# Expert-value stage: a new split between gathered and dense columns, with the SBUF layout of its row buffers and coefficient halves moved to match

A Trainium2 kernel in raw Bass, reviewed for correctness before it was run.

## The reference

~~~python
import math
import jax, jax.numpy as jnp
from jax import lax
import numpy as np
D_MODEL = 2048
BATCH = 1
SEQ = 256
DEPTH = 1
HEAD_DIM = 128
N_HEADS = D_MODEL // HEAD_DIM
MIX_W = N_HEADS * HEAD_DIM
A_HEADS = 3 * N_HEADS // 8
C_HEADS = N_HEADS // 4
B_HEADS = N_HEADS - A_HEADS - C_HEADS
A_W = A_HEADS * HEAD_DIM
B_W = B_HEADS * HEAD_DIM
C_W = C_HEADS * HEAD_DIM
DIL_PATTERNS = ((128, 1), (512, 4), (2048, 16))
BAND_BLK = 128
NSA_KV = 2
NSA_GROUP = B_HEADS // NSA_KV
KV_W = NSA_KV * HEAD_DIM
CMP_LEN = 32
CMP_STRIDE = 16
SLC_LEN = 64
SLC_TOPN = 8
NSA_WINDOW = 512
FORCE = 1e4
MOBA_BLK = 256
MOBA_TOPK = 3
GATHER_QBLK = 16
REL_BUCKETS = 32
REL_MAX_DIST = 1024
PEER_HEADS = 8
PEER_NKEYS = 128
PEER_EXPERTS = PEER_NKEYS * PEER_NKEYS
PEER_DQ = 256
PEER_TOPK = 16
PEER_TOKBLK = 128
PLE_DIM = 256
EPS = 1e-6
PROJ_SPLITS = (A_W, A_W, A_W, B_W, KV_W, KV_W, KV_W, KV_W, KV_W, KV_W, 3 * B_HEADS, C_W, C_W, C_W)
PROJ_COLS = sum(PROJ_SPLITS)
PROJ_BOUNDS = tuple(int(c) for c in np.cumsum(PROJ_SPLITS)[:-1])
kernel_name = 'hybrid_dilated_nsa_moba_peer'
def rmsnorm(x, g):
    x32 = x.astype(jnp.float32)
    y = x32 * lax.rsqrt(jnp.mean(x32 * x32, axis=-1, keepdims=True) + EPS)
    return (y * g.astype(jnp.float32)).astype(x.dtype)
def rel_bucket(dist):
    exact = REL_BUCKETS // 2
    d = jnp.maximum(dist, 0)
    logd = jnp.log(jnp.maximum(d, 1).astype(jnp.float32) / exact)
    large = exact + (logd / math.log(REL_MAX_DIST / exact) * (REL_BUCKETS - exact)).astype(jnp.int32)
    large = jnp.clip(large, exact, REL_BUCKETS - 1)
    return jnp.where(d < exact, d, large)
def masked_softmax(s, mask):
    s = jnp.where(mask, s.astype(jnp.float32), -jnp.inf)
    m = jnp.max(s, axis=-1, keepdims=True)
    m = jnp.where(jnp.isfinite(m), m, 0.0)
    e = jnp.exp(s - m)
    z = jnp.sum(e, axis=-1, keepdims=True)
    zs = jnp.where(z > 0, z, 1.0)
    p = e / zs
    lse = jnp.where(z > 0, m + jnp.log(zs), -jnp.inf)
    return p, lse[..., 0]
def merge_partials(outs, lses):
    w = jax.nn.softmax(jnp.stack(lses, axis=0), axis=0)
    o = jnp.sum(w[..., None] * jnp.stack(outs, axis=0).astype(jnp.float32), axis=0)
    return o.astype(outs[0].dtype)
def banded_attention(q, k, v, n_back, dist_scale, bias_tab):
    n, l, h, hd = q.shape
    blk = BAND_BLK
    nb = l // blk
    npv = -(-n_back // blk)
    w = (npv + 1) * blk
    pad = ((0, 0), (npv * blk, 0), (0, 0), (0, 0))
    kb = jnp.pad(k, pad).reshape(n, nb + npv, blk, h, hd)
    vb = jnp.pad(v, pad).reshape(n, nb + npv, blk, h, hd)
    kwin = jnp.concatenate([kb[:, j:j + nb] for j in range(npv + 1)], axis=2)
    vwin = jnp.concatenate([vb[:, j:j + nb] for j in range(npv + 1)], axis=2)
    qb = q.reshape(n, nb, blk, h, hd)
    s = jnp.einsum('nbqhd,nbkhd->nbhqk', qb, kwin).astype(jnp.float32) * (hd ** -0.5)
    dist = jnp.arange(blk)[:, None] - jnp.arange(w)[None, :] + npv * blk
    bias = bias_tab[rel_bucket(dist * dist_scale)].astype(jnp.float32)
    s = s + jnp.transpose(bias, (2, 0, 1))
    kpos = jnp.arange(nb)[:, None] * blk + jnp.arange(w)[None, :] - npv * blk
    mask = ((dist >= 0) & (dist <= n_back))[None, :, :] & (kpos >= 0)[:, None, :]
    p, lse = masked_softmax(s, mask[None, :, None])
    o = jnp.einsum('nbhqk,nbkhd->nbqhd', p.astype(v.dtype), vwin)
    return o.reshape(n, l, h, hd), jnp.transpose(lse, (0, 1, 3, 2)).reshape(n, l, h)
def dilated_attention(q, k, v, bias_tab):
    b, s, h, hd = q.shape
    outs, lses = [], []
    for window, dil in DIL_PATTERNS:
        l = s // dil
        lp = -(-l // BAND_BLK) * BAND_BLK
        def to_res(t):
            t = t.reshape(b, l, dil, h, hd).transpose(0, 2, 1, 3, 4).reshape(b * dil, l, h, hd)
            return jnp.pad(t, ((0, 0), (0, lp - l), (0, 0), (0, 0)))
        o, lse = banded_attention(to_res(q), to_res(k), to_res(v), window // dil, dil, bias_tab)
        outs.append(o[:, :l].reshape(b, dil, l, h, hd).transpose(0, 2, 1, 3, 4).reshape(b, s, h, hd))
        lses.append(lse[:, :l].reshape(b, dil, l, h).transpose(0, 2, 1, 3).reshape(b, s, h))
    return merge_partials(outs, lses)
def nsa_attention(q, kc, vc, ks, vs, kw, vw, gates, cmp_wk, cmp_wv, cmp_pos, bias_tab):
    b, s, h, hd = q.shape
    f32 = jnp.float32
    scale = hd ** -0.5
    pos = jnp.arange(s)
    qg = q.reshape(b, s, NSA_KV, NSA_GROUP, hd)
    ncmp = (s - CMP_LEN) // CMP_STRIDE + 1
    cidx = jnp.arange(ncmp)[:, None] * CMP_STRIDE + jnp.arange(CMP_LEN)[None, :]
    k_cmp = jnp.einsum('bnlgd,lde->bnge', kc[:, cidx] + cmp_pos[:, None, :], cmp_wk)
    v_cmp = jnp.einsum('bnlgd,lde->bnge', vc[:, cidx] + cmp_pos[:, None, :], cmp_wv)
    s_c = jnp.einsum('bqgrd,bngd->bgrqn', qg, k_cmp).astype(f32) * scale
    cend = jnp.arange(ncmp) * CMP_STRIDE + CMP_LEN - 1
    dist_c = pos[:, None] - cend[None, :]
    bias_c = bias_tab[rel_bucket(dist_c)].astype(f32).reshape(s, ncmp, NSA_KV, NSA_GROUP)
    s_c = s_c + bias_c.transpose(2, 3, 0, 1)
    p_c, _ = masked_softmax(s_c, dist_c >= 0)
    o_cmp = jnp.einsum('bgrqn,bngd->bqgrd', p_c.astype(vc.dtype), v_cmp).reshape(b, s, h, hd)
    nslc = s // SLC_LEN
    cstart = jnp.arange(ncmp) * CMP_STRIDE
    sstart = jnp.arange(nslc) * SLC_LEN
    cover = ((cstart[:, None] < sstart[None, :] + SLC_LEN)
             & (cstart[:, None] + CMP_LEN > sstart[None, :])).astype(f32)
    imp = jnp.einsum('bgrqn,nj->bgqj', p_c, cover)
    qblk = pos // SLC_LEN
    jb = jnp.arange(nslc)
    forced = (jb[None, :] == 0) | (jb[None, :] == qblk[:, None]) | (jb[None, :] == qblk[:, None] - 1)
    future = jb[None, :] > qblk[:, None]
    imp = jnp.where(forced, FORCE, jnp.where(future, -FORCE, imp))
    topn = min(SLC_TOPN, nslc)
    _, sel = lax.top_k(imp, topn)
    ksb = ks.transpose(0, 2, 1, 3).reshape(b, NSA_KV, nslc, SLC_LEN * hd)
    vsb = vs.transpose(0, 2, 1, 3).reshape(b, NSA_KV, nslc, SLC_LEN * hd)
    nq = s // GATHER_QBLK
    q_ch = qg.reshape(b, nq, GATHER_QBLK, NSA_KV, NSA_GROUP, hd).transpose(1, 0, 2, 3, 4, 5)
    sel_ch = sel.reshape(b, NSA_KV, nq, GATHER_QBLK, topn).transpose(2, 0, 1, 3, 4)
    tab = bias_tab.reshape(REL_BUCKETS, NSA_KV, NSA_GROUP)
    bi = jnp.arange(b)[:, None, None]
    gi = jnp.arange(NSA_KV)[None, :, None]
    kk_len = topn * SLC_LEN
    def sel_block(args):
        ci, qc, ic = args
        flat = ic.reshape(b, NSA_KV, GATHER_QBLK * topn)
        kk = ksb[bi, gi, flat].reshape(b, NSA_KV, GATHER_QBLK, kk_len, hd)
        vv = vsb[bi, gi, flat].reshape(b, NSA_KV, GATHER_QBLK, kk_len, hd)
        sc = jnp.einsum('bqgrd,bgqkd->bgrqk', qc, kk).astype(f32) * scale
        qpos = ci * GATHER_QBLK + jnp.arange(GATHER_QBLK)
        kpos = (ic[..., None] * SLC_LEN + jnp.arange(SLC_LEN)).reshape(b, NSA_KV, GATHER_QBLK, kk_len)
        dist = qpos[None, None, :, None] - kpos
        bias = tab[rel_bucket(dist), jnp.arange(NSA_KV)[None, :, None, None]].astype(f32)
        sc = sc + jnp.moveaxis(bias, -1, 2)
        p, _ = masked_softmax(sc, (dist >= 0)[:, :, None])
        return jnp.einsum('bgrqk,bgqkd->bqgrd', p.astype(vv.dtype), vv)
    o_sel = lax.map(sel_block, (jnp.arange(nq), q_ch, sel_ch))
    o_sel = o_sel.transpose(1, 0, 2, 3, 4, 5).reshape(b, s, h, hd)
    o_win, _ = banded_attention(q, jnp.repeat(kw, NSA_GROUP, axis=2), jnp.repeat(vw, NSA_GROUP, axis=2),
                                NSA_WINDOW - 1, 1, bias_tab)
    return gates[..., 0:1] * o_cmp + gates[..., 1:2] * o_sel + gates[..., 2:3] * o_win
def moba_attention(q, k, v, bias_tab):
    b, s, h, hd = q.shape
    f32 = jnp.float32
    scale = hd ** -0.5
    sp = -(-s // MOBA_BLK) * MOBA_BLK
    pad = ((0, 0), (0, sp - s), (0, 0), (0, 0))
    q, k, v = jnp.pad(q, pad), jnp.pad(k, pad), jnp.pad(v, pad)
    nblk = sp // MOBA_BLK
    qb = q.reshape(b, nblk, MOBA_BLK, h, hd)
    kb = k.reshape(b, nblk, MOBA_BLK, h, hd)
    vb = v.reshape(b, nblk, MOBA_BLK, h, hd)
    s_o = jnp.einsum('bnqhd,bnkhd->bnhqk', qb, kb).astype(f32) * scale
    dist_o = jnp.arange(MOBA_BLK)[:, None] - jnp.arange(MOBA_BLK)[None, :]
    s_o = s_o + jnp.transpose(bias_tab[rel_bucket(dist_o)].astype(f32), (2, 0, 1))
    p_o, lse_o = masked_softmax(s_o, dist_o >= 0)
    o_own = jnp.einsum('bnhqk,bnkhd->bnqhd', p_o.astype(v.dtype), vb).reshape(b, sp, h, hd)
    lse_own = jnp.transpose(lse_o, (0, 1, 3, 2)).reshape(b, sp, h)
    ntop = min(MOBA_TOPK, nblk - 1)
    if ntop == 0:
        return o_own[:, :s]
    kmean = jnp.mean(kb.astype(f32), axis=2)
    gate = jnp.einsum('bshd,bnhd->bhsn', q.astype(f32), kmean)
    qblk_all = jnp.arange(sp) // MOBA_BLK
    past = jnp.arange(nblk)[None, :] < qblk_all[:, None]
    gate = jnp.where(past, gate, -jnp.inf)
    _, sel = lax.top_k(gate, ntop)
    kbf = kb.transpose(0, 3, 1, 2, 4).reshape(b, h, nblk, MOBA_BLK * hd)
    vbf = vb.transpose(0, 3, 1, 2, 4).reshape(b, h, nblk, MOBA_BLK * hd)
    nq = sp // GATHER_QBLK
    q_ch = q.reshape(b, nq, GATHER_QBLK, h, hd).transpose(1, 0, 2, 3, 4)
    sel_ch = sel.reshape(b, h, nq, GATHER_QBLK, ntop).transpose(2, 0, 1, 3, 4)
    bi = jnp.arange(b)[:, None, None]
    hi = jnp.arange(h)[None, :, None]
    kk_len = ntop * MOBA_BLK
    def blk_fn(args):
        ci, qc, ic = args
        flat = ic.reshape(b, h, GATHER_QBLK * ntop)
        kk = kbf[bi, hi, flat].reshape(b, h, GATHER_QBLK, kk_len, hd)
        vv = vbf[bi, hi, flat].reshape(b, h, GATHER_QBLK, kk_len, hd)
        sc = jnp.einsum('bqhd,bhqkd->bhqk', qc, kk).astype(f32) * scale
        qpos = ci * GATHER_QBLK + jnp.arange(GATHER_QBLK)
        kpos = (ic[..., None] * MOBA_BLK + jnp.arange(MOBA_BLK)).reshape(b, h, GATHER_QBLK, kk_len)
        dist = qpos[None, None, :, None] - kpos
        sc = sc + bias_tab[rel_bucket(dist), jnp.arange(h)[None, :, None, None]].astype(f32)
        valid = ic < (qpos // MOBA_BLK)[None, None, :, None]
        p, lse = masked_softmax(sc, jnp.repeat(valid, MOBA_BLK, axis=-1))
        o = jnp.einsum('bhqk,bhqkd->bqhd', p.astype(vv.dtype), vv)
        return o, jnp.transpose(lse, (0, 2, 1))
    o_g, lse_g = lax.map(blk_fn, (jnp.arange(nq), q_ch, sel_ch))
    o_g = o_g.transpose(1, 0, 2, 3, 4).reshape(b, sp, h, hd)
    lse_g = lse_g.transpose(1, 0, 2, 3).reshape(b, sp, h)
    return merge_partials([o_own, o_g], [lse_own, lse_g])[:, :s]
def hybrid_mixer(a, w_in, cmp_wk, cmp_wv, cmp_pos, out_norm, w_out, rel_bias):
    b, s, _ = a.shape
    (qa, ka, va, qb, kc, vc, ks, vs, kw, vw, gt, qc, kc_c, vc_c) = jnp.split(a @ w_in, PROJ_BOUNDS, axis=-1)
    def hs(t):
        return t.reshape(b, s, -1, HEAD_DIM)
    tab_a = rel_bias[:, :A_HEADS]
    tab_b = rel_bias[:, A_HEADS:A_HEADS + B_HEADS]
    tab_c = rel_bias[:, A_HEADS + B_HEADS:]
    oa = dilated_attention(hs(qa), hs(ka), hs(va), tab_a)
    gates = jax.nn.sigmoid(gt.astype(jnp.float32)).astype(a.dtype).reshape(b, s, B_HEADS, 3)
    ob = nsa_attention(hs(qb), hs(kc), hs(vc), hs(ks), hs(vs), hs(kw), hs(vw), gates,
                       cmp_wk, cmp_wv, cmp_pos, tab_b)
    oc = moba_attention(hs(qc), hs(kc_c), hs(vc_c), tab_c)
    g_a, g_b, g_c = jnp.split(out_norm, [A_W, A_W + B_W])
    y = jnp.concatenate([rmsnorm(oa.reshape(b, s, A_W), g_a),
                         rmsnorm(ob.reshape(b, s, B_W), g_b),
                         rmsnorm(oc.reshape(b, s, C_W), g_c)], axis=-1)
    return y @ w_out
def peer_ffn(x, wq, subkeys, u, v):
    b, s, d = x.shape
    q = (x @ wq).reshape(b, s, PEER_HEADS, 2, PEER_DQ // 2)
    sc = jnp.einsum('bshcd,hckd->bshck', q, subkeys).astype(jnp.float32)
    top_s, top_i = lax.top_k(sc, PEER_TOPK)
    cand = top_s[..., 0, :, None] + top_s[..., 1, None, :]
    cand_i = top_i[..., 0, :, None] * PEER_NKEYS + top_i[..., 1, None, :]
    best_s, best_j = lax.top_k(cand.reshape(b, s, PEER_HEADS, PEER_TOPK * PEER_TOPK), PEER_TOPK)
    expert = jnp.take_along_axis(cand_i.reshape(b, s, PEER_HEADS, PEER_TOPK * PEER_TOPK), best_j, axis=-1)
    g = jax.nn.softmax(best_s, axis=-1)
    nt = (b * s) // PEER_TOKBLK
    hk = PEER_HEADS * PEER_TOPK
    xs = x.reshape(nt, PEER_TOKBLK, d)
    es = expert.reshape(nt, PEER_TOKBLK, hk)
    gs = g.reshape(nt, PEER_TOKBLK, hk).astype(x.dtype)
    def tok_fn(args):
        xc, ec, gc = args
        act = jax.nn.gelu(jnp.einsum('td,tkd->tk', xc, u[ec]), approximate=False)
        return jnp.einsum('tk,tkd->td', gc * act, v[ec])
    return lax.map(tok_fn, (xs, es, gs)).reshape(b, s, d)
def setup_inputs(seed: int = 0) -> dict:
    key = jax.random.key(seed)
    k = jax.random.split(key, 20)
    f32 = jnp.float32
    def nrm(kk, shape, scale):
        return jax.random.normal(kk, shape, f32) * scale
    return {
        'x': nrm(k[0], (BATCH, SEQ, D_MODEL), 1.0),
        'p': nrm(k[1], (DEPTH, BATCH, SEQ, PLE_DIM), 1.0),
        'ln_mix': 1.0 + nrm(k[2], (DEPTH, D_MODEL), 0.02),
        'w_in': nrm(k[3], (DEPTH, D_MODEL, PROJ_COLS), D_MODEL ** -0.5),
        'cmp_wk': nrm(k[4], (DEPTH, CMP_LEN, HEAD_DIM, HEAD_DIM), (CMP_LEN * HEAD_DIM) ** -0.5),
        'cmp_wv': nrm(k[5], (DEPTH, CMP_LEN, HEAD_DIM, HEAD_DIM), (CMP_LEN * HEAD_DIM) ** -0.5),
        'cmp_pos': nrm(k[6], (DEPTH, CMP_LEN, HEAD_DIM), 0.1),
        'out_norm': 1.0 + nrm(k[7], (DEPTH, MIX_W), 0.02),
        'w_out': nrm(k[8], (DEPTH, MIX_W, D_MODEL), MIX_W ** -0.5),
        'rel_bias': nrm(k[9], (REL_BUCKETS, N_HEADS), 0.5),
        'ln_ffn': 1.0 + nrm(k[10], (DEPTH, D_MODEL), 0.02),
        'peer_wq': nrm(k[11], (DEPTH, D_MODEL, PEER_HEADS * PEER_DQ), D_MODEL ** -0.5),
        'peer_keys': nrm(k[12], (DEPTH, PEER_HEADS, 2, PEER_NKEYS, PEER_DQ // 2), (PEER_DQ // 2) ** -0.5),
        'peer_u': nrm(k[13], (DEPTH, PEER_EXPERTS, D_MODEL), D_MODEL ** -0.5),
        'peer_v': nrm(k[14], (DEPTH, PEER_EXPERTS, D_MODEL), PEER_HEADS ** -0.5),
        'ln_ple': 1.0 + nrm(k[15], (DEPTH, D_MODEL), 0.02),
        'ple_gate': nrm(k[16], (DEPTH, D_MODEL, D_MODEL), D_MODEL ** -0.5),
        'ple_proj': nrm(k[17], (DEPTH, PLE_DIM, D_MODEL), PLE_DIM ** -0.5),
        'ln_final': 1.0 + nrm(k[18], (D_MODEL,), 0.02),
    }
def reference(x, p, ln_mix, w_in, cmp_wk, cmp_wv, cmp_pos, out_norm, w_out, rel_bias, ln_ffn,
              peer_wq, peer_keys, peer_u, peer_v, ln_ple, ple_gate, ple_proj, ln_final):
    h = x
    for i in range(DEPTH):
        h = h + hybrid_mixer(rmsnorm(h, ln_mix[i]), w_in[i], cmp_wk[i], cmp_wv[i], cmp_pos[i],
                             out_norm[i], w_out[i], rel_bias)
        h = h + peer_ffn(rmsnorm(h, ln_ffn[i]), peer_wq[i], peer_keys[i], peer_u[i], peer_v[i])
        gate = jax.nn.sigmoid((rmsnorm(h, ln_ple[i]) @ ple_gate[i]).astype(jnp.float32)).astype(h.dtype)
        h = h + gate * (p[i] @ ple_proj[i])
    return rmsnorm(h, ln_final)
_drawn_inputs = setup_inputs
def setup_inputs(seed=0):
    import zlib
    import numpy as np
    out = dict(_drawn_inputs(seed))
    spreads = {}
    factors = {'out_norm': 2.83, 'ln_ffn': 8.617, 'ln_ple': 64.0, 'ln_final': 8.126}
    for name, (base, spread) in spreads.items():
        noise = np.random.default_rng([zlib.crc32(name.encode()), seed]).standard_normal(out[name].shape)
        drawn = base * np.exp(spread * noise) if base else spread * noise
        out[name] = __import__('jax').numpy.asarray(drawn.astype(out[name].dtype))
    for name, factor in factors.items():
        out[name] = (out[name] * factor).astype(out[name].dtype)
    return out
~~~

## The kernel before

This version passed the check below.

Parts that the change does not touch are left out, as marked.

~~~python
import math
import numpy as np
import concourse.bass as bass
from concourse import mybir
SEQ, D, HD = 256, 2048, 128
P = 128
TT = SEQ // P
KT = D // P
A_H, B_H, C_H, KV = 6, 6, 4, 2
NH = A_H + B_H + C_H
GROUP = B_H // KV
GATES = 3 * B_H
CMP_LEN, CMP_STRIDE = 32, 16
NCMP = (SEQ - CMP_LEN) // CMP_STRIDE + 1
NCMP0 = (P - CMP_LEN) // CMP_STRIDE + 1
PEER_H, NKEYS, TOPK = 8, 128, 16
PLE = 256
BUCKETS, MAX_DIST = 32, 1024
EPS = 1e-6
SCALE = HD ** -0.5
NEG = -1e30
TAKEN = -3e38
QA, KA, VA = 0, A_H, 2 * A_H
QB = 3 * A_H
KC, VC = QB + B_H, QB + B_H + KV
KS, VS, KW, VW = VC + KV, VC + 2 * KV, VC + 3 * KV, VC + 4 * KV
QC = VW + KV
KCC, VCC = QC + C_H, QC + 2 * C_H
UNITS = VCC + C_H
GATE_COL = QC * P
V_GROUPS = {u // 2 for u in (*range(VA, VA + A_H), *range(VS, VS + KV), *range(VW, VW + KV), *range(VCC, VCC + C_H))}
IN_ORDER = [KC // 2, VC // 2, *range(QB // 2, KC // 2), KS // 2, VS // 2, KW // 2, VW // 2,
            *[(u + 2 * n) // 2 for n in range(A_H // 2) for u in (QA, KA, VA)],
            QC // 2, KCC // 2, QC // 2 + 1, KCC // 2 + 1, VCC // 2, VCC // 2 + 1]
AT_GROUP = {g: n for n, g in enumerate(IN_ORDER)}
PLAIN_GROUPS = 3
def accumulators():
    of_chunk, last_of_group, count = [], [], 0
    for n, g in enumerate(IN_ORDER):
        apart = int(n >= PLAIN_GROUPS and g not in V_GROUPS)
        of_chunk += [count, count + apart]
        count += 1 + apart
        last_of_group.append(count)
    return of_chunk, last_of_group
ACC_OF, EVACS = accumulators()
def by_unit(j):
    return j // 2 >= PLAIN_GROUPS and IN_ORDER[j // 2] not in V_GROUPS
UNIT_ORD = {j: n for n, j in enumerate(j for j in range(2 * len(IN_ORDER)) if by_unit(j))}
Q_UNIT = [*range(QA, QA + A_H), *range(QB, QB + B_H), *range(QC, QC + C_H)]
SQ_UNIT = [*range(KA, KA + A_H), *range(KS, KS + B_H), *range(KCC, KCC + C_H)]
CHUNK_K, CHUNK_C = 8, 256
XP, XK = 4, 4
HALVED = 3
WQ_K, WQ_RING = 8, 4
WQ_PER = KT // WQ_K
WQ_AHEAD = 4
RING = 4
GRING = 8
SIDE, SIDE_FROM = 8, 4
SLOTS = PEER_H * TOPK
VBLK = 3
VGATH = 704
VDENSE = D - VGATH
VCOLS = [448, 448, 448]
VRING = 4
VROWS = 8
VBODY = 8
TOKB = 4
RLEN = 384
def bias_table():
    dist = 255 - np.arange(RLEN)
    d = np.maximum(dist, 0)
    exact = BUCKETS // 2
    logd = np.log(np.maximum(d, 1).astype(np.float32) / np.float32(exact))
    large = exact + (logd / np.float32(math.log(MAX_DIST / exact)) * np.float32(BUCKETS - exact)).astype(np.int32)
    bucket = np.where(d < exact, d, np.clip(large, exact, BUCKETS - 1))
    out = np.zeros((BUCKETS + 2, NH + RLEN), np.float32)
    out[BUCKETS, :A_H] = 1.0
    out[BUCKETS + 1, A_H:NH] = 1.0
    out[bucket, NH + np.arange(RLEN)] = 1.0
    count = (dist <= 128).astype(int) + (dist % 4 == 0) + (dist % 16 == 0)
    dilated = np.where((dist >= 0) & (count > 0), np.log(np.maximum(count, 1)), NEG)
    out[BUCKETS, NH:] = dilated
    out[BUCKETS + 1, NH:] = np.where(dist >= 0, 0.0, NEG)
    return out
def calls():
    out = []
    for h in range(B_H):
        g = h // GROUP
        out.append((QB + h, KS + g, VS + g, A_H + h, A_H + h, "full", 3 * h + 1, True, False))
        out.append((QB + h, KW + g, VW + g, A_H + h, A_H + h, "full", 3 * h + 2, False, False))
        out.append((QB + h, g, g, A_H + h, A_H + h, "cmp", 3 * h, False, True))
    for h in range(A_H):
        out.append((QA + h, KA + h, VA + h, h, h, "full", None, True, True))
    for h in range(C_H):
        out.append((QC + h, KCC + h, VCC + h, A_H + B_H + h, A_H + B_H + h, "full", None, True, True))
    return out
class Steps:
    def __init__(self, eng, sem):
        self.eng, self.sem, self.n, self.base = eng, sem, 0, 0
    def did(self, ins):
        ins.then_inc(self.sem, 1)
        self.n += 1
    def wait(self):
        self.eng.wait_ge(self.sem, self.base + self.n)
    def wait_apart(self):
        self.wait()
        self.eng.nop(nofuse=True)
    def enter(self, turn, per_turn):
        self.before, self.per_turn = self.n, per_turn
        self.base, self.n = self.before + turn * per_turn, 0
    def leave(self, turns):
        assert self.n == self.per_turn, (self.n, self.per_turn)
        self.base, self.n = 0, self.before + turns * self.per_turn
def build(nc, x, p, ln_mix, w_in, cmp_wk, cmp_wv, cmp_pos, out_norm, w_out, rel_bias, ln_ffn,
          peer_keys, peer_u, ln_ple, ple_gate, ple_proj, ln_final, table, xt, gmix_in, v_gathered, v_dense, wq_packed, win_packed, out):
    fp32, f32r, i32, u32 = mybir.dt.float32, mybir.dt.float32r, mybir.dt.int32, mybir.dt.uint32
    ALU, ACT, AX = mybir.AluOpType, mybir.ActivationFunctionType, mybir.AxisListType
    base = -(-nc.sbuf_base // 64) * 64
    size = {fp32: 4, f32r: 4, i32: 4, u32: 4}
    def at(name, offset, shape, dt=fp32):
        return nc.alloc_sbuf_tensor_at(name, shape, dt, offset=base + offset)
    def placer(start):
        cursor = [start]
        def place(name, shape, dt=fp32):
            o = cursor[0]
            cursor[0] += -(-int(np.prod(shape[1:])) * size[dt] // 32) * 32
            return at(name, o, shape, dt)
        return place, cursor
    KB = 1024
    hres = at("hres", 0, [P, TT, D])
    xn = at("xn", 16 * KB, [P, TT, D])
    xraw = at("xraw", 0, [P, KT, SEQ])
    xsq = at("xsq", 136 * KB, [P, KT, SEQ])
    rstdb = at("rstdb", 198 * KB + 512, [P, SEQ])
    xpart = at("xpart", 186 * KB, [P, XP, XK // 2, SEQ])
    gain = at("gain", 32 * KB, [P, D])
    bias = at("bias", 16 * KB, [P, NH, RLEN])
    raw = [at(f"raw{r}", (40 + 8 * r) * KB, [P, CHUNK_K, CHUNK_C]) for r in range(RING)]
    whi = [at(f"whi{b}", (72 + 8 * b) * KB, [P, CHUNK_K, CHUNK_C], f32r) for b in range(2)]
    wlo = [at(f"wlo{b}", (88 + 8 * b) * KB, [P, CHUNK_K, CHUNK_C], f32r) for b in range(2)]
    xt2 = at("xt2", 104 * KB, [P, 2, KT, SEQ], f32r)
    xthi, xtlo = xt2[:, 0, :, :], xt2[:, 1, :, :]
    pr = at("pr", 136 * KB, [P, UNITS, SEQ])
    o_att = 0
    sc = [at(f"sc{b}", o_att + b * 1536, [P, RLEN]) for b in range(2)]
    pb = [at(f"pb{b}", o_att + 3072 + b * 1536, [P, RLEN]) for b in range(3)]
    gatest = at("gatest", o_att + 3072, [GATES, SEQ])
    pts = [at(f"pts{b}", o_att + 7680 + b * 1536, [P, RLEN]) for b in range(2)]
    wcmp = [at("wk_cmp", 136 * KB, [P, CMP_LEN, HD]), at("wv_cmp", 172 * KB, [P, CMP_LEN, HD])]
    orms = at("orms", 184 * KB, [P, 3, SEQ])
    wqraw = [at(f"wqraw{r}", (40, 48, 56, 152)[r] * KB, [P, WQ_K, CHUNK_C]) for r in range(WQ_RING)]
    wq_ahead = [at(f"wq_ahead{r}", (72, 88, 80, 96)[r] * KB, [P, WQ_K, CHUNK_C]) for r in range(WQ_AHEAD)]
    xf = at("xf", 136 * KB, [P, KT, SEQ])
    fsq = [at(f"fsq{b}", (168 + 2 * b) * KB, [P, TT, CHUNK_C]) for b in range(4)]
    qt = at("qt", 64 * KB, [P, 4, 2, SEQ])
    keyst = at("keyst", 190 * KB, [P, 2 * PEER_H, NKEYS])
    scores = at("scores", 168 * KB, [P, TT * PEER_H, 2, NKEYS])
    keys = at("keys", 176 * KB, [P, 2 * PEER_H, HD])
    pproj = [at(f"pproj{k}", (160, 32)[k] * KB, [P, D]) for k in range(PLE // P)]
    pp_made = at("pp_made", 56 * KB, [P, TT, D])
    ptile = at("ptile", 40 * KB, [P, TT, PLE])
    ptt = at("ptt", 42 * KB, [P, PLE // P, SEQ])
    spread = at("spread", 32 * KB, [P, TT, NKEYS, P])
    rows = [at(f"rows{r}", (96 + 8 * r) * KB, [P, D]) for r in range(GRING)]
    side_row = at("side_row", 160 * KB, [P, D])
    early_rows = [at(f"early_rows{r}", (72, 88, 80)[r] * KB, [P, D]) for r in range(3)] + rows[0:5]
    step0_rows, late_rows = 2 * rows[1:5], rows[5:8] + rows[0:5]
    HOTS = [2, 4]
    o_spread = [190 * KB, 160 * KB]
    tsl = [at("tsl0", 198 * KB, [P, 3, P]), at("tsl1", 201 * KB, [P, 3, P])]
    hots = [[at(f"hots_{t}_{b}", o_spread[t] + 4 * b * KB, [P, 2, TOKB, NKEYS]) for b in range(HOTS[t])] for t in range(TT)]
    hot1 = [[pair[:, 0, :, :] for pair in hots[t]] for t in range(TT)]
    hot2 = [[pair[:, 1, :, :] for pair in hots[t]] for t in range(TT)]
    vraw = [at(f"vraw{r}", 176 * KB + 4 * VDENSE * r, [P, VDENSE]) for r in range(VRING)]
    vlo = [at(f"vlo{r}", 176 * KB + 4 * VDENSE * r, [P, VDENSE], f32r) for r in range(VRING)]
    vhi = [at(f"vhi{b}", 160 * KB + 4 * VDENSE * b, [P, VDENSE], f32r) for b in range(2)]
    vrow = [at(f"vrow{r}", 16 * KB + 4 * VGATH * r, [P, VGATH]) for r in range(5)]
    vrow += [at(f"vrow{r}", 160 * KB + 8 * VDENSE + 4 * VGATH * (r - 5), [P, VGATH]) for r in (5, 6)]
    chi = [at(f"chi{b}", 16 * KB + 20 * VGATH + b * KB, [P, TT, P], f32r) for b in range(2)]
    clo = [at(f"clo{b}", 176 * KB + 4 * VRING * VDENSE + b * KB, [P, TT, P], f32r) for b in range(2)]
    assert 8 * VDENSE + 8 * VGATH <= 16 * KB and 4 * VRING * VDENSE + 2 * KB <= 24 * KB and 20 * VGATH + 2 * KB <= 16 * KB
    pp = at("pp", 136 * KB, [P, TT, D])
    squares = at("squares", 160 * KB, [P, TT, D])
    sig = [at(f"sig{b}", (152 + 2 * b) * KB, [P, TT * CHUNK_C]) for b in range(2)]
    place, cursor = placer(172 * KB)
    wg = place("wg", [P, KT, GATES])
    wghi = place("wghi", [P, KT, GATES], f32r)
    wglo = place("wglo", [P, KT, GATES], f32r)
    tabl = place("tabl", [BUCKETS + 2, NH + RLEN])
    rvec = at("rvec", 152 * KB, [NH, RLEN])
    assert cursor[0] <= 184 * KB
    place, cursor = placer(188 * KB)
    vct = place("vct", [P, KV, NCMP])
    xcmp = place("xcmp", [P, 2, CMP_LEN, KV, NCMP])
    kct = place("kct", [P, KV, NCMP])
    gates = place("gates", [P, TT, GATES])
    ksb = place("ksb", [KV * NCMP, 2, HD])
    vcm = place("vcm", [P, KV, HD])
    assert cursor[0] <= 200 * KB, cursor[0]
    place, cursor = placer(184 * KB)
    s1 = place("s1", [P, 2, NKEYS])
    s2 = place("s2", [P, 2, NKEYS])
    cand = place("cand", [P, TOPK, TOPK])
    cand2 = place("cand2", [P, TOPK, TOPK])
    pick = place("pick", [P, 2, TOPK, TOPK])
    assert cursor[0] <= 190 * KB
    place, cursor = placer(200 * KB)
    ident = place("ident", [P, P])
    ones = place("ones", [P, P])
    posn = at("posn", 200 * KB + 1024, [CMP_LEN, HD])
    ongn = at("ongn", 200 * KB + 1536, [NH, HD])
    gainn = at("gainn", 200 * KB + 2048, [2 * KT, HD])
    vrow.append(at("vrow_last", cursor[0], [P, VGATH]))
    slot_idx = place("slot_idx", [P, 2, TT * SLOTS])
    top = place("top", [P, 2, TOPK])
    topi = place("topi", [P, 2, TOPK], u32)
    topf = place("topf", [P, 2, TOPK])
    best = place("best", [P, TOPK])
    bestj = place("bestj", [P, TOPK], u32)
    bidx = place("bidx", [P, 2, TOPK], u32)
    bidxf = place("bidxf", [P, 2, TOPK])
    slot_row = place("slot_row", [P, TT * SLOTS], i32)
    slot_coef = place("slot_coef", [P, TT * SLOTS])
    post = place("post", [P, CMP_LEN])
    ongt = place("ongt", [P, NH])
    valid = place("valid", [P, 1])
    ssq = place("ssq", [P, TT])
    rstd = place("rstd", [P, TT])
    negmax = [place(f"negmax{b}", [P, TT]) for b in range(2)]
    zsum = [place(f"zsum{b}", [P, TT]) for b in range(2)]
    rz = [place(f"rz{b}", [P, TT]) for b in range(2)]
    picked = place("picked", [P, 2, TOPK])
    nbest = place("nbest", [P, 1])
    iota = place("iota", [P, NKEYS])
    expert = [place(f"expert{b}", [P, TOPK], i32) for b in range(2)]
    gsum = [place(f"gsum{b}", [P, 1]) for b in range(2)]
    gexp = [place(f"gexp{b}", [P, TOPK]) for b in range(2)]
    dots = [place(f"dots{b}", [P, TOPK]) for b in range(2)]
    gel = [place(f"gel{b}", [P, TOPK]) for b in range(2)]
    gaint = place("gaint", [P, 2, KT])
    gmix = place("gmix", [P, KT])
    ssqs = place("ssqs", [P, TT, D // CHUNK_C])
    vidx = [place(f"vidx{r}", [P, TT, VBODY // 2], i32) for r in range(2)]
    assert base + cursor[0] <= nc.sbuf_usable_end, (base + cursor[0], nc.sbuf_usable_end)
    SPREAD_BANK = [6, 7, 0, 1]
    banks = nc.alloc_psum_tensor("banks", [P, 8, 512], fp32)
    bank = [banks[:, b, :] for b in range(8)]
    X_BANKS = [(4, 8), (0, 4)]
    iotap = bank[2][:, 0:NKEYS]
    v_blocks = [slice(sum(VCOLS[:b]), sum(VCOLS[:b + 1])) for b in range(VBLK)]
    xps = [banks[:, a:b, :].rearrange("p b c -> p (b c)") for a, b in X_BANKS]
    rsmall = nc.dram_tensor("bias_of_heads", (1, NH * RLEN), fp32, kind="Internal").ap()
    rdram = nc.dram_tensor("bias_by_distance", (P, NH * RLEN), fp32, kind="Internal").ap()
    ppdram = nc.dram_tensor("p_projected", (P, TT, D), fp32, kind="Internal").ap()
    def sem(name):
        return nc.alloc_semaphore(name)
    dve_step, pool_step = sem("dve_step"), sem("pool_step")
    const_ready = sem("const_ready")
    xt_in = [sem(f"x_transposed_in{p}") for p in range(XP)]
    xt_ss = sem("xt_square_sums")
    half_in = [sem(f"first_half_in{n}") for n in range(HALVED)]
    rstd_tr = sem("rstd_transposed")
    low_copied = sem("low_products_copied")
    x_in, small_in, keys_in = sem("x_in"), sem("small_in"), sem("keys_in")
    wg_in, wcmp_in, pproj_in = sem("wg_in"), sem("wcmp_in"), sem("pproj_in")
    gain_in = sem("gain_in")
    norms = ["mix", "ffn", "ple", "fin"]
    norm_sq = {n: sem(f"{n}_squared") for n in norms[:3]}
    norm_root = {n: sem(f"{n}_root") for n in norms[:3]}
    norm_done = {n: sem(f"{n}_normed") for n in norms}
    tr_done = {n: sem(f"{n}_transposed") for n in norms[1:3]}
    tr_hi = {n: sem(f"{n}_xthi") for n in norms[:3]}
    tr_lo = {n: sem(f"{n}_xtlo") for n in ("mix", "ple")}
    stages = ["in", "out", "wq", "gate"]
    landed = [sem(f"weights_landed{r}") for r in range(RING)]
    hi_ready = {s: sem(f"{s}_whi") for s in stages if s != "wq"}
    lo_ready = {s: sem(f"{s}_wlo") for s in stages if s != "wq"}
    mm_done = {s: sem(f"{s}_products") for s in stages}
    evac = {s: sem(f"{s}_evacuated") for s in stages}
    NG = {"in": UNITS * P // CHUNK_C, "out": D // CHUNK_C, "wq": D // CHUNK_C, "gate": D // CHUNK_C}
    TURNS = {t: NG[t] // 2 for t in stages}
    TURNS["wq"] -= WQ_AHEAD // WQ_RING
    TURNS_BEFORE = {s: sum(TURNS[t] for t in stages[:n]) for n, s in enumerate(stages)}
    ahead_in = [sem(f"query_weights_ahead{n}") for n in range(2)]
    small_tr, small_sb = sem("small_transposed"), sem("small_copied")
    r_made, r_out, bias_in = sem("bias_by_head_made"), sem("r_out"), sem("bias_in")
    gate_split, gate_stage = sem("gate_weights_split"), sem("gate_stages")
    GATE_MM, GATE_SCALED, GATE_SIG, GATE_TR, GATE_SB = 1, 2, 3, 4, 5
    cmp_tr = sem("cmp_values_transposed")
    xcmp_ready, cmp_mm, cmp_sb = sem("xcmp_ready"), sem("cmp_mm"), sem("cmp_sb")
    s_score, s_biased, s_prob, s_norm = sem("scores_ready"), sem("biased"), sem("probs"), sem("probs_normalised")
    s_pt, s_pts, s_pv, s_ot = sem("probs_transposed"), sem("probs_t_copied"), sem("pv_done"), sem("head_out")
    sq_added = sem("squares_added")
    g_sq, g_sum, g_root, g_rstd = sem("group_squares"), sem("group_sums"), sem("group_root"), sem("group_rstd")
    y_ready, y_hi, y_lo = sem("y_ready"), sem("y_hi"), sem("y_lo")
    kt_mm, kt_sb, sc_mm, sc_sb = sem("keys_transposed"), sem("keys_copied"), sem("key_scores"), sem("key_scores_copied")
    routed, gate_exp = sem("expert_rows"), sem("gate_exp")
    first_queries, first_sb, first_sc = sem("first_tile_queries"), sem("first_tile_queries_copied"), sem("first_tile_scores")
    s1_ready, s1_read, chosen, unpacked = sem("step_scores"), sem("step_scores_read"), sem("experts_chosen"), sem("choices_unpacked")
    pick_step, nbest_ready, x_copied = sem("pick_step"), sem("nbest_ready"), sem("x_in_psum")
    fetched = [sem(f"rows_fetched{r}") for r in range(GRING)]
    eaten = sem("rows_used")
    side_landed, side_made, side_dotted = sem("side_row_landed"), sem("side_products"), sem("side_dots")
    gelu_ready = sem("gelu_ready")
    tsl_mm, tsl_sb = [[sem(f"{n}{t}") for t in range(TT)] for n in ("slots_transposed", "slots_copied")]
    hot_dist, hot_unit = sem("hot_distances"), sem("hot_units")
    hot_ready, weighted = sem("tile0_one_hots"), sem("tile1_weighted_one_hots")
    hot2_ready = sem("tile1_one_hots")
    spread_mm, spread_sb = [[sem(f"{n}{t}") for t in range(TT)] for n in ("spread_products", "spread_copied")]
    v_landed = [sem(f"v_landed{r}") for r in range(VRING)]
    chi_ready, clo_ready, vhi_ready, vlo_ready = sem("chi_ready"), sem("clo_ready"), sem("vhi_ready"), sem("vlo_ready")
    v_hi_mm, v_lo_mm = sem("v_hi_products"), sem("v_lo_products")
    vidx_ready, v_used = sem("vidx_ready"), sem("v_rows_used")
    U_FETCHES = [PEER_H * TT * TOPK // GRING] * GRING
    U_FETCHES[SIDE % GRING] -= TT * PEER_H - SIDE_FROM
    coef_ready, pp_out, pp_in, p_in = sem("coef_ready"), sem("pp_out"), sem("pp_in"), sem("p_in")
    pt2_mm, pt2_sb, pp_mm, pp_sb = sem("p_transposed"), sem("p_copied"), sem("pp_mm"), sem("pp_sb")
    ple_added, out_sem = sem("ple_added"), sem("out_written")
    fin_root, v_final, sums_added = sem("final_root"), sem("v_last_products"), sem("v_sums_added")
    sqrt_done = sem("final_root_taken")
    ple_sq, gained, fin_done = sem("ple_squares"), sem("gain_applied"), [sem(f"final_half{h}") for h in range(2)]
    T_BLOCKS = (0, 1, 2, 3)
    FIRST_OVER_HOTS = (5, 6, 7)
    T_BANKS = [(6, 7), (2, 5)]
    CALLS = calls()
    NC_ = len(CALLS)
    CMP_PARTS = 4
    CALL_AT = {2 * AT_GROUP[VW // 2] + 2 + c: c for c in range(3 * B_H + A_H)}
    CALL_AT |= {2 * AT_GROUP[KCC // 2 + 1] + 1 + n: 3 * B_H + A_H + n for n in range(C_H)}
    IN_CHUNKS = 2 * NG["in"]
    SUM_X_AT, ROOT_X_AT = (4, 6), 4
    GATE_AT, GATE_TR_AT, CMP_AT, CMP_TR_AT = 5, 7, (12, 13, 15, 17), (18, 19)
    CMP_LOAD_AT = (8, 10, 12, 14)
    LAST_B, LAST_A = 2 * AT_GROUP[VW // 2] + 1 + 3 * B_H, 2 * AT_GROUP[VW // 2] + 1 + 3 * B_H + A_H
    SQUARE_B_AT, SUM_AT = LAST_B + 3, (LAST_B + 4, LAST_A + 3)
    ROOT_AT, RECIP_AT, SCALE_AT = (LAST_B + 5, LAST_A + 4), (LAST_B + 6, LAST_A + 5), (LAST_B + 7, LAST_A + 6)
    HEAD_ORD = {}
    for c, call in enumerate(CALLS):
        if call[7]:
            HEAD_ORD[call[4]] = len(HEAD_ORD)
    LAST = {c: call[4] for c, call in enumerate(CALLS) if call[8]}
    GROUPS = [(0, A_H), (A_H + B_H, NH), (A_H, A_H + B_H)]
    Y_ORDER = (2, 0, 1)
    def heads(n, units):
        a, b = GROUPS[n]
        return pr[:, units[a]:units[a] + b - a, :]
    def in_bank(j):
        a = ACC_OF[j]
        return bank[4] if a == 2 else bank[a % 2] if a < 2 else bank[(a - PLAIN_GROUPS) % 2]
    def unit_weights(chunk_tile):
        return chunk_tile[:, :, :].rearrange("p k (u c) -> p (k u) c", u=2)
    PEER_STEPS = TT * PEER_H
    def dots_through(s):
        return (SIDE_FROM * TOPK + (TOPK - 1) * (s - SIDE_FROM)) if not isinstance(s, int) or s >= SIDE_FROM else s * TOPK
    def slot_free(s, k):
        return (TOPK - 1) * (s - SIDE_FROM) + SIDE_FROM * TOPK - GRING + k + 1
    PAIRS = PEER_STEPS // 2
    HALF = PAIRS // TT
    SPREADS = P // TOKB
    PER_STEP = SPREADS // PEER_H
    PICK_AT = 13
    V_TURNS = NKEYS // VBODY
    WIDE_TURNS = 3
    WIDE_BANKS = {"out": [(0, 1), (4, 5)], "gate": [(0, 1), (3, 4)]}
    def wide(chunk_tile):
        return chunk_tile[:, :, :].rearrange("p (a b) c -> p a (b c)", b=2)
    def group_sum(stage, g):
        n, h = divmod(g, 2)
        if n < WIDE_TURNS:
            a = WIDE_BANKS[stage][n % 2][0]
            return banks[:, a:a + TT, h * CHUNK_C:(h + 1) * CHUNK_C]
        return bank[WIDE_BANKS[stage][n % 2][h]][:, :].rearrange("p (t c) -> p t c", t=TT)
    def products_for(g):
        return RING * (g // 2 + 1) if g // 2 < WIDE_TURNS else 2 * g + 2
    def in_split(n):
        return 2 * n if n < HALVED else n + HALVED
    def weights_of(stage):
        return {"in": w_in, "out": w_out, "gate": ple_gate}[stage]
    block = nc.Block()
    with block:
        @block.sync
        def _(sp):
# ... lines 384 to 475 left out
            def v_load(c, r):
                sp.dma_start(vraw[r % VRING][:, :], vview[:, bass.ds(c, 1), :]
                             .rearrange("q o d -> q (o d)")).then_inc(v_landed[r % VRING], 16)
            for c in range(VBODY):
                if c >= VRING:
                    sp.wait_ge(v_lo_mm, c - VRING + 1)
                v_load(c, c)
            with sp.Fori(1, V_TURNS) as i:
                for r in range(VBODY):
                    sp.wait_ge(v_lo_mm, VBODY * i + r - VRING + 1)
                    v_load(VBODY * i + r, r)
            sp.wait_ge(clo_ready, NKEYS - VRING)
            stream("gate", NG["gate"])
            sp.dma_start(gain[:, :], ln_final[None, :].partition_broadcast(P)).then_inc(gain_in, 16)
# ... lines 490 to 496 left out
        def _(pool):
# ... lines 498 to 586 left out
            PICK_STEPS = 11
            SIDE_AT, PIECES_AT = 10, (3, 4, 5, 6)
            PIECE = D // len(PIECES_AT)
# ... lines 590 to 707 left out
        def _(act):
# ... lines 709 to 1032 left out
            def v_halves(i, r, peeled=False):
                c = VBODY * i + r
                if not (peeled and r < 2):
                    act.wait_ge(v_lo_mm, c - 1)
                act.copy(chi[r % 2][:, :, :], spread[:, :, bass.ds(c, 1), :].rearrange("p a o t -> p a (o t)"))\
                    .then_inc(chi_ready, 1)
                act.wait_ge(v_landed[r % VRING], 16 * (VBODY // VRING * i + r // VRING + 1))
                if not (peeled and r < 2):
                    act.wait_ge(v_hi_mm, c - 1)
                act.copy(vhi[r % 2][:, :], vraw[r % VRING][:, :]).then_inc(vhi_ready, 1)
            for r in range(VBODY):
                v_halves(0, r, True)
# ... lines 1045 to 1106 left out
        def _(dve):
# ... lines 1108 to 1361 left out
            ROUTE_STEPS = 2 + 2 + 3 + 1 + 3 + 1
# ... lines 1363 to 1426 left out
            STEP_WORK = ROUTE_STEPS + 1
# ... lines 1428 to 1475 left out
            def use_v_row(i, r, tt, peeled):
                n = TT * r + tt
                dve.wait_ge(fetched[n % VROWS], 16 * (U_FETCHES[n % VROWS] + TT * VBODY // VROWS * i + n // VROWS + 1))
                if not (peeled and r == 0):
                    dve.wait_ge(v_used, TT * VBODY * i + n - TT + 1)
                dve.scalar_tensor_tensor(out=hres[:, tt, 0:VGATH], in0=vrow[n % VROWS][:, :],
                                         scalar=slot_coef[:, bass.ds(VBODY * i + r + tt * SLOTS, 1)],
                                         in1=hres[:, tt, 0:VGATH], op0=ALU.mult, op1=ALU.add).then_inc(v_used, 1)
            def v_lows(i, r, peeled=False):
                c = VBODY * i + r
                dve.wait_ge(chi_ready, c + 1)
                if not (peeled and r < 2):
                    dve.wait_ge(v_hi_mm, c - 1)
                dve.tensor_tensor(clo[r % 2][:, :, :], spread[:, :, bass.ds(c, 1), :].rearrange("p a o t -> p a (o t)"),
                                  chi[r % 2][:, :, :].bitcast(fp32), ALU.subtract).then_inc(clo_ready, 1)
                use_v_row(i, r, 0, peeled)
                dve.wait_ge(vhi_ready, c + 1)
                dve.tensor_tensor(vlo[r % VRING][:, :], vraw[r % VRING][:, :], vhi[r % 2][:, :].bitcast(fp32),
                                  ALU.subtract).then_inc(vlo_ready, 1)
                use_v_row(i, r, 1, peeled)
# ... lines 1496 to 1500 left out
            for b in range(VBLK):
                for tt in range(TT):
                    dve.wait_ge(v_final, TT * b + tt + 1)
                    cols = hres[:, tt, VGATH + v_blocks[b].start:VGATH + v_blocks[b].stop]
                    dve.tensor_tensor(cols, cols, bank[tt * VBLK + VBLK - 1 - b][:, 0:VCOLS[b]], ALU.add)\
                        .then_inc(sums_added, 1)
            dve.wait_ge(small_sb, 3)
# ... lines 1508 to 1581 left out
        def _(pe):
# ... lines 1583 to 1949 left out
            def v_block(tt, b):
                return bank[tt * VBLK + VBLK - 1 - b][:, 0:VCOLS[b]], v_blocks[b]
            def v_products(i, r, first=False):
                c = VBODY * i + r
                pe.wait_ge(vhi_ready, c + 1)
                for x in (chi[r % 2], clo[r % 2]):
                    if x is clo[r % 2]:
                        pe.wait_ge(clo_ready, c + 1)
                    for tt in range(TT):
                        for b in range(VBLK):
                            dst, cols = v_block(tt, b)
                            last = pe.matmul(dst, x[:, tt, :], vhi[r % 2][:, cols], start=first and x is chi[0],
                                             stop=False, skip_group_check=True)
                last.then_inc(v_hi_mm, 1)
                pe.wait_ge(vlo_ready, c + 1)
                for tt in range(TT):
                    for b in range(VBLK):
                        dst, cols = v_block(tt, b)
                        last = pe.matmul(dst, chi[r % 2][:, tt, :], vlo[r % VRING][:, cols], start=False, stop=False,
                                         skip_group_check=True)
                last.then_inc(v_lo_mm, 1)
# ... lines 1971 to 1982 left out
            for b in range(VBLK):
                for tt in range(TT):
                    dst, cols = v_block(tt, b)
                    for n, (x, v) in enumerate(((chi, vhi[r % 2]), (clo, vhi[r % 2]), (chi, vlo[r % VRING]))):
                        last = pe.matmul(dst, x[r % 2][:, tt, :], v[:, cols], start=False, stop=n == 2,
                                         skip_group_check=True)
# ... lines 1989 to 2020 left out
NAMES = ["x", "p", "ln_mix", "w_in", "cmp_wk", "cmp_wv", "cmp_pos", "out_norm", "w_out", "rel_bias", "ln_ffn",
# ... lines 2022 to 2033 left out
def kernel(**inputs):
# ... lines 2035 to 2038 left out
    for name in NAMES:
        a = np.ascontiguousarray(inputs[name])
        arrays[f"{name}_dram"] = a
        args.append(nc.dram_tensor(f"{name}_dram", a.shape, mybir.dt.from_np(a.dtype), kind="ExternalInput").ap())
    arrays["table_dram"] = bias_table()
    args.append(nc.dram_tensor("table_dram", arrays["table_dram"].shape, mybir.dt.float32, kind="ExternalInput").ap())
# ... lines 2045 to 2048 left out
    for name, a in (("xt", xt), ("ln_mix_by_partition", inputs["ln_mix"].reshape(KT, P).T),
                    ("peer_v_gathered", v[:, :VGATH]), ("peer_v_dense", v[:, VGATH:]), ("peer_wq_packed", wq),
                    ("w_in_packed", packed_in(inputs["w_in"][0]))):
        arrays[f"{name}_dram"] = np.ascontiguousarray(a)
        args.append(nc.dram_tensor(f"{name}_dram", arrays[f"{name}_dram"].shape, mybir.dt.float32,
                                   kind="ExternalInput").ap())
    args.append(nc.dram_tensor("out_dram", (1, SEQ, D), mybir.dt.float32, kind="ExternalOutput").ap())
# ... lines 2056 to 2059 left out
~~~

## The change

The expert-value product splits its 2048 columns between a per-slot gather handled by the vector engine and a dense matmul over all experts. The change moves 64 more columns to the gather, so the dense part becomes 1280 columns cut as 512, 512 and 256, which fills PSUM banks and streams less dense data. The wider gathered rows take the space behind `vrow` 0 to 4, so `chi` moves next to `clo` behind the now smaller `vraw` ring. The layout assertion is rewritten for the new arrangement.

~~~diff
--- before.py
+++ after.py
@@ -58,11 +58,11 @@
 GRING = 8
 SIDE, SIDE_FROM = 8, 4
 SLOTS = PEER_H * TOPK
 VBLK = 3
-VGATH = 704
+VGATH = 768
 VDENSE = D - VGATH
-VCOLS = [448, 448, 448]
+VCOLS = [512, 512, 256]
 VRING = 4
 VROWS = 8
 VBODY = 8
 TOKB = 4
@@ -176,11 +176,12 @@
     vlo = [at(f"vlo{r}", 176 * KB + 4 * VDENSE * r, [P, VDENSE], f32r) for r in range(VRING)]
     vhi = [at(f"vhi{b}", 160 * KB + 4 * VDENSE * b, [P, VDENSE], f32r) for b in range(2)]
     vrow = [at(f"vrow{r}", 16 * KB + 4 * VGATH * r, [P, VGATH]) for r in range(5)]
     vrow += [at(f"vrow{r}", 160 * KB + 8 * VDENSE + 4 * VGATH * (r - 5), [P, VGATH]) for r in (5, 6)]
-    chi = [at(f"chi{b}", 16 * KB + 20 * VGATH + b * KB, [P, TT, P], f32r) for b in range(2)]
-    clo = [at(f"clo{b}", 176 * KB + 4 * VRING * VDENSE + b * KB, [P, TT, P], f32r) for b in range(2)]
-    assert 8 * VDENSE + 8 * VGATH <= 16 * KB and 4 * VRING * VDENSE + 2 * KB <= 24 * KB and 20 * VGATH + 2 * KB <= 16 * KB
+    o_halves = 176 * KB + 4 * VRING * VDENSE
+    chi = [at(f"chi{b}", o_halves + b * KB, [P, TT, P], f32r) for b in range(2)]
+    clo = [at(f"clo{b}", o_halves + (2 + b) * KB, [P, TT, P], f32r) for b in range(2)]
+    assert 8 * VDENSE + 8 * VGATH <= 16 * KB and 4 * VRING * VDENSE + 4 * KB <= 24 * KB and 20 * VGATH <= 16 * KB
     pp = at("pp", 136 * KB, [P, TT, D])
     squares = at("squares", 160 * KB, [P, TT, D])
     sig = [at(f"sig{b}", (152 + 2 * b) * KB, [P, TT * CHUNK_C]) for b in range(2)]
     place, cursor = placer(172 * KB)
~~~

## The check

The check is the build for the chip, then a run in the instruction-level simulator with its race detector on. The run must end, and the outputs must be finite and agree with the reference within bounds. The ways it can end:

A. it passes
B. a data race: two accesses to the same memory (SBUF, PSUM or DRAM) that nothing orders, a PSUM bank conflict among them
C. a semaphore race: a wait that different increments can meet, or an increment or clear that is not ordered with a wait and can change what the wait sees
D. deadlock or hang: instructions wait on each other for ever, whether the build finds the cycle, the simulator stops, or the run times out
E. NaN or inf turns up in an output or on the way
F. wrong values: finite, but they differ from the reference by more than the check allows
G. a read of memory that was never written or still holds another tile's data, or an access out of bounds
H. the build refuses the kernel: no space, an operand or instruction that the hardware rules do not allow, or a check of the builder such as low-precision accumulation
I. the chip stops the program with an error

## The review, before the run

**Sizes.** `VDENSE` is 2048 - 768 = 1280, and `VCOLS` sums to 1280. Row buffers take 4·768 = 3072 bytes, and `vraw`/`vlo` slots take 5120 bytes.

**Regions covered by the assertion.**
- `vrow` 0–4 occupy 16–31 KB, which is safe.
- `vhi` occupies 160–170 KB, and `vrow` 5 and 6 end exactly at 176 KB.
- `vraw` occupies 176–196 KB, `chi` 196–198 KB and `clo` 198–200 KB, ending where `ident` begins.
- All three terms hold: 16384 ≤ 16 KB, 24576 ≤ 24 KB and 15360 ≤ 16 KB.

**New place of `chi`.** It lies over the second tile-0 one-hot pair (194–198 KB) and `keyst`. The first `chi` copy reads `spread` for all tokens of both tiles. It must therefore follow the spread evacuations, which follow PE's last read of the one-hots. The old `vraw[3]` and `clo` already covered these bytes. No later buffer shown uses 196–200 KB.

**PSUM.** `v_block` uses banks 0–5, one group per bank. A 512-column fp32 output is exactly one 2 KiB bank, the limit given by the Trainium skill's "PSUM — Partial Sum Buffer". `start=first and x is chi[0]` clears only that group's own bank. The final adds use the same `v_blocks`, so the column ranges agree.

**Semaphores.** No count changes. `VRING`, `VROWS`, `VBODY` and `VBLK` are unchanged, and so are the waits on `v_used`, `fetched`, `v_hi_mm` and `v_lo_mm`.

**Least trusted place: the eighth row buffer.** The assertion does not cover `vrow.append(at("vrow_last", cursor[0], [P, VGATH]))`. It starts at 200 KB + 1024, after `ident` and `ones`, without advancing the cursor. It is a deliberate overlay on the tensors placed next:
- `slot_idx` 2048 bytes, running total 2048
- `top`, `topi`, `topf` 384 bytes, running total 2432
- `best`, `bestj` 128 bytes, running total 2560
- `bidx`, `bidxf` 256 bytes, running total 2816
- `slot_row` 1024 bytes, from 2816 to 3840

The old row was 4·704 = 2816 bytes and stopped exactly at `slot_row`. The new row is 3072 bytes, so its last 256 bytes cover `slot_row[:, 0:64]`. Under the slot order of `slot_coef` (`VBODY * i + r + tt * SLOTS`), those are the row numbers of tile 0's slots 0 to 63.

`slot_row` should be live throughout this stage. `expert` keeps only two steps, so the small `vidx` ring, four slots per tile at a time, must be filled from `slot_row` as the turns advance. That code is hidden, but no other integer buffer holds all 256 slots.

**Ordering.** Row `n = TT * r + tt` goes to `vrow[n % VROWS]`, so n = 7 (r = 3, tt = 1) is the first gather into `vrow_last`. With eight buffers free, eight gathers can be issued at once. The next `vidx` fill, for slots 4–7 or 8–11 onward, reads `slot_row` while a gather into `vrow_last` can be in flight.

The waits were designed for `vrow` reuse. `v_used` proves that an earlier row was consumed, but it says nothing about the gather just issued. Issue order on Pool does not help, because it is the DMA's completion semaphore, not its issue, that shows that its data has landed (the Trainium skill's "DMA: Bandwidth & Descriptors"). A write to `slot_row` bytes and a read of them are therefore unordered, which the race detector should report.

If the hidden code happened to order them, the contents would still be destroyed. Later indices would be float bit patterns of expert values, either huge or negative, giving an out-of-range gather or wrong rows. The build should accept the overlap, because `alloc_sbuf_tensor_at` already carries many overlays and no assertion covers this one.

**Numerics** are otherwise unchanged: the same three-product split, with more columns accumulated exactly in fp32.

Chances: A 4%, B 62%, C 1%, D 1%, E 3%, F 10%, G 17%, H 1%, I 1%.

Forecast: B

## The result

The version failed with a data race.

~~~text
RaceCondition: Single-core race (core 0)
WRITE(vrow_last_167) without proper synchronization with prior op READ(slot_row_176) which is Pool instruction #586, but this WRITE is only synchronized with Pool instructions through #578. The current op is SDMA packets on SWDGE queue 0 (qPoolDynamic) engines 0,1,2,3,4,5,6,7,8,9,10,11,12,13,14,15 (#274 on engine 0).
Prior Instruction I-2527 :  PL TensorCopy out=[dt.int32@vidx1_206_set:[[8, 128], [1, 8]]] in=[dt.int32@slot_row_176_set+4:[[256, 128], [128, 2], [1, 4]]]  update:S[vidx_ready]++1
Current Instruction I-2532 :  PL DMACopy out=[dt.float32@vrow_last_167_set:[[768, 128], [1, 768]]] in=[dt.float32@peer_v_gathered_dram_set:[[768, 16384], [1, 768]], dt.int32@vidx0_205_set+7:[[8, 128], [1, 1]], R[Pool_last_index_2530]] queue=qPoolDynamic mode=Copy oob_is_err=True cce_op=AluOpType.bypass single_packet=False ant_dge_precooked=False  update:S[rows_fetched7]+=16
~~~

## The repair

A later version passed the same check. Against the failing version:

~~~diff
--- before.py
+++ after.py
@@ -215,34 +215,34 @@
     vrow.append(at("vrow_last", cursor[0], [P, VGATH]))
     slot_idx = place("slot_idx", [P, 2, TT * SLOTS])
     top = place("top", [P, 2, TOPK])
     topi = place("topi", [P, 2, TOPK], u32)
     topf = place("topf", [P, 2, TOPK])
     best = place("best", [P, TOPK])
     bestj = place("bestj", [P, TOPK], u32)
     bidx = place("bidx", [P, 2, TOPK], u32)
     bidxf = place("bidxf", [P, 2, TOPK])
+    picked = place("picked", [P, 2, TOPK])
+    expert = [place(f"expert{b}", [P, TOPK], i32) for b in range(2)]
+    gexp = [place(f"gexp{b}", [P, TOPK]) for b in range(2)]
     slot_row = place("slot_row", [P, TT * SLOTS], i32)
     slot_coef = place("slot_coef", [P, TT * SLOTS])
     post = place("post", [P, CMP_LEN])
     ongt = place("ongt", [P, NH])
     valid = place("valid", [P, 1])
     ssq = place("ssq", [P, TT])
     rstd = place("rstd", [P, TT])
     negmax = [place(f"negmax{b}", [P, TT]) for b in range(2)]
     zsum = [place(f"zsum{b}", [P, TT]) for b in range(2)]
     rz = [place(f"rz{b}", [P, TT]) for b in range(2)]
-    picked = place("picked", [P, 2, TOPK])
     nbest = place("nbest", [P, 1])
     iota = place("iota", [P, NKEYS])
-    expert = [place(f"expert{b}", [P, TOPK], i32) for b in range(2)]
     gsum = [place(f"gsum{b}", [P, 1]) for b in range(2)]
-    gexp = [place(f"gexp{b}", [P, TOPK]) for b in range(2)]
     dots = [place(f"dots{b}", [P, TOPK]) for b in range(2)]
     gel = [place(f"gel{b}", [P, TOPK]) for b in range(2)]
     gaint = place("gaint", [P, 2, KT])
     gmix = place("gmix", [P, KT])
     ssqs = place("ssqs", [P, TT, D // CHUNK_C])
     vidx = [place(f"vidx{r}", [P, TT, VBODY // 2], i32) for r in range(2)]
     assert base + cursor[0] <= nc.sbuf_usable_end, (base + cursor[0], nc.sbuf_usable_end)
     SPREAD_BANK = [6, 7, 0, 1]
     banks = nc.alloc_psum_tensor("banks", [P, 8, 512], fp32)
~~~

## Which parts matter

Each of these was run through the same check:

- only the part of the repair at lines 224 to 224 (from `slot_row = place("slot_row", [P, TT * SLOTS], i32)`) of the failing version: was refused by the build ("AssertionError: SBUF tensor gaint_207 at offset=229312 size=128 overflows SBUF (229440 > 229376) /   line 2060, in kernel: build(nc, *args) /   line 245, in build: gaint = place("gaint", [P, 2, KT])")

## Why

**The fault.** `VGATH = 768` makes every gathered row 4·768 = 3072 bytes. The eighth row buffer sits on lines that the change did not touch:

`vrow.append(at("vrow_last", cursor[0], [P, VGATH]))`

It is laid over the tensors placed next, because the cursor does not advance past it. From `slot_idx` to `bidxf` those take 2048 + 3·128 + 2·64 + 2·128 = 2816 bytes, and `slot_row` follows. The old row was 4·704 = 2816 bytes and ended exactly there. The new row covers the first 256 bytes of `slot_row`, which are columns 0 to 63, the row numbers of tile 0's slots 0 to 63.

**The message.** The prior op copies `slot_row` at element offset 4, pattern `[128, 2], [1, 4]`, into `vidx1`. It reads columns 4–7 and 132–135. Columns 4–7 lie 2832 to 2848 bytes after the start of the row, inside the overlap. Columns 132–135 lie outside it.

The current op is the gather into `vrow_last`. It takes its index from `vidx0` element 7 and raises `rows_fetched7`. With `vidx` shaped `[P, TT, VBODY // 2]`, element 7 is tt = 1, r = 3, so n = `TT * r + tt` = 7.

The copy (I-2527) stands before the gather (I-2532) in Pool's stream. The gather's write is ordered only after Pool instructions through #578, and the copy is #586. The Trainium skill's "GPSIMD Engine Reference" says that the completion of a Pool instruction holds back only what waits on its semaphore, not the next Pool instruction. The pair is therefore an unordered write after read.

Behind the reported pair is a worse effect. The gather destroys row numbers that later fills should need. By instruction order slots 4–7 have been copied, and slots 0–3 evidently sit in `vidx0`. Tile 0's slots 8 to 63 would then be read as fp32 bits. The later fills are on lines left out, so this is inferred from the one copy shown and from 16 turns of 8 slots.

**The repair.** `picked` (128 bytes), `expert` (2·64) and `gexp` (2·64) now stand before `slot_row`. It starts 3200 bytes after the start of the row, past the row's end at 3072. The two tensors no longer share a byte, so this is a cure and not a silenced check. The newly covered tensors, `picked` and `expert`, end exactly at 3072. That their accesses are ordered before the gathers rests on the passing run, since their uses are not shown.

By this arithmetic `gexp` is not covered and need not have moved (not run).

**Why the deletions matter.** The part run alone added the three lines and kept the old placements. That places the same 384 bytes twice, and the build refused it at `gaint`, 64 bytes past 229376. From that offset, the failing layout ends at 229248, at most 128 bytes short of the limit. A plain gap of 256 bytes before `slot_row` would not fit either (not run). The lines have to be moved, not added.

A wait on `vidx_ready` before the gather would answer only the reported pair and leave `slot_row` overwritten (not run).

The moved `chi` and `clo`, the new `VCOLS` and the rewritten assertion stay as they are in the passing version. They have no part in the fault. The assertion simply has no term for `vrow_last`.

**Not settled.** No run shows which values or errors would follow if the detector were off.

## On a chip

Yes, it would do harm: the gather really writes expert values over `slot_row[:, 0:64]`, and later index fills would read them as row numbers, giving wrong rows or an index out of range on a DMA marked `oob_is_err=True`. This rests on the layout arithmetic in the code and the tool's two instructions; the later fills are on lines left out, and nothing was run on a chip.

## The review in hindsight

The review named the cause and the letter. The deciding step was to sum the tensors placed after `vrow_last` and find that 2816 bytes equalled the old row exactly, so that "its last 256 bytes cover `slot_row[:, 0:64]`". It also named the right first gather, n = 7. Its inference that `vidx` is filled from `slot_row` is confirmed by the tool's copy.

One real flaw is the direction of the pair. The review wrote that the next fill "reads `slot_row` while a gather into `vrow_last` can be in flight", and argued from the DMA's completion semaphore. In the tool's report the fill comes first in Pool's stream and the gather writes after it. What is missing for this pair is an order behind the copy's completion, not behind the DMA's; whether a later fill also lacks one behind the DMA is on lines left out. The fill into the second `vidx` buffer can be issued ahead of the last gather from the first, so both directions deserved a look.

## What to carry to other kernels

When a size constant grows, recompute the end of every buffer whose shape uses it, including those laid over other tensors, and list which tensors the added bytes now reach. A layout assertion protects only the buffers in its terms; here the failing buffer had none, and its old size fitted with no byte to spare. To make room, look for tensors that are dead before the overlay is written, check that their last accesses are ordered before its first write, and move them under it, removing their old placements, because adding without removing overflowed SBUF here.
